# A change to a kernel

A Trainium2 kernel in raw Bass. Each change is traced through the code before it is run; then its result is given, and at the end why.

## The inputs

From the reference program:

~~~python
D_MODEL = 1024
BATCH = 1
SEQ = 512
DEPTH = 2
CHUNK = 64
Q_BLOCK = 128
EPS = 1e-6
ML_HEADS = 4
ML_HD = 256
ML_W = ML_HEADS * ML_HD
ML_CONV = 4
GLA_HEADS = 4
GLA_DK = 64
GLA_DV = 128
GLA_WK = GLA_HEADS * GLA_DK
GLA_W = GLA_HEADS * GLA_DV
GLA_RANK = 16
GLA_TAU = 16.0
DSA_HEADS = 4
DSA_HD = 128
DSA_W = DSA_HEADS * DSA_HD
IDX_HEADS = 8
IDX_DIM = 64
TOPK_MAX = 256
REL_BUCKETS = 32
REL_MAX_DIST = 128
D_MIX = ML_W + GLA_W + DSA_W
COLUMN_LAYOUT = (
    ('ml_q', ML_W), ('ml_k', ML_W), ('ml_v', ML_W), ('ml_o', ML_W), ('ml_z', ML_W),
    ('ml_i', ML_HEADS), ('ml_f', ML_HEADS),
    ('gla_q', GLA_WK), ('gla_k', GLA_WK), ('gla_v', GLA_W), ('gla_a', GLA_RANK), ('gla_r', GLA_W),
    ('dsa_q', DSA_W), ('dsa_k', DSA_W), ('dsa_v', DSA_W), ('dsa_z', DSA_W),
    ('idx_q', IDX_HEADS * IDX_DIM), ('idx_k', IDX_DIM), ('idx_w', IDX_HEADS),
)
N_IN = sum(width for _, width in COLUMN_LAYOUT)
DEPTH_2 = 1
RWKV_HEAD_DIM = 64
DECAY_LORA = 64
N_DIR = 2
def setup_inputs(seed=0):
    out = dict(first_inputs(seed))
    for name, value in second_inputs(seed + 1).items():
        if name != "x":
            out[name + "_2"] = value
    return out
def setup_inputs(seed=0):
    import zlib
    import numpy as np
    out = dict(_drawn_inputs(seed))
    spreads = {}
    factors = {'ml_conv_b': 6.492,
     'ml_b_i': 64.0,
     'ml_norm_g': 3.843,
     'gla_b_a': 8.0,
     'gla_norm_g': 6.122,
     'dsa_q_g': 8.0,
     'dsa_k_g': 8.0,
     'rel_bias': 5.349,
     'rwkv_w2_2': 22.35,
     'rwkv_a2_2': 8.0,
     'rwkv_k_k_2': 16.924,
     'rwkv_k_a_2': 3.056,
     'rwkv_ln_w_2': 15.224,
     'rwkv_ln_b_2': 64.0,
     'da_lq2_2': 3.403,
     'da_lk2_2': 6.97,
     'da_subln_w_2': 12.445,
     'norm_ple_2': 200.0,
     'da_lq1_2': 3.726,
     'da_lk1_2': 3.182,
     'norm_ffn_2': 3.507,
     'rwkv_r_k_2': 3.645}
    for name, (base, spread) in spreads.items():
        noise = np.random.default_rng([zlib.crc32(name.encode()), seed]).standard_normal(out[name].shape)
        drawn = base * np.exp(spread * noise) if base else spread * noise
        out[name] = jnp.asarray(drawn.astype(out[name].dtype))
    for name, factor in factors.items():
        out[name] = (out[name] * factor).astype(out[name].dtype)
    return out
~~~

## The kernel

This version passes the check below. Parts that the changes do not touch are left out, as marked.

~~~python
from contextlib import ExitStack, contextmanager
import math
import concourse.bass as bass
from concourse import mybir
F32 = mybir.dt.float32
F32R = mybir.dt.float32r
ALU = mybir.AluOpType
ACT = mybir.ActivationFunctionType
AX_X = mybir.AxisListType.X
P = 128
S = 512
T = S // P
# ... lines 13 to 26 left out
ML_H, ML_T = 4, 8
# ... lines 28 to 60 left out
        self.eng, self.sem, self.n = eng, sem, 0
    def op(self, ins):
        self.n += 1
        ins.then_inc(self.sem, 1)
# ... lines 65 to 81 left out
class Side:
    def __init__(self, names, tensor=None, scalar=None, vector=None):
        self.names, self.tensor, self.scalar, self.vector = names, tensor, scalar, vector
# ... lines 85 to 92 left out
    return Side([n for side in sides for n in side.names], run(0), run(1), run(2))
def turns(n):
    for _ in range(n):
        yield
# ... lines 97 to 103 left out
def product_stage(nc, m, weights, units, splits=(), all_first=False, side=None, banks=NB, norm=None, begun=None, begun_split=NSPLIT, ahead=(), late=(), held=(), stores=(), scaled=None, arrive=(), arrivals=None, constants=()):
# ... lines 105 to 113 left out
    bank, before, last_in = [], [], {}
# ... lines 115 to 131 left out
    side = side or Side([], *[(lambda eng, sem: iter(())) for _ in range(3)])
    loads = norm or ()
    with stage(nc, *side.names, *(arrivals.names if arrivals else ()), "loaded", "xn_ready", "mm_ready", "tile_free", "granule_used", "act_evac", "dve_evac", "dve_own", "high_ready", "low_ready", "x_high", "late", "stored",
# ... lines 135 to 220 left out
        def _(act):
            def high(g):
                if g >= loaded:
                    act.wait_ge(sem[f"raw{raw_of(g)}_loaded"], loads_of(g))
                act.activation(m.wh[:, split_of(g), :], m.raw[:, raw_of(g), :], ACT.Copy).then_inc(sem["high_ready"], 1)
# ... lines 226 to 234 left out
            for n, (x, h, l) in enumerate(splits[0:4] if scaled else ()):
                act.wait_ge(sem["xn_ready"], n + 1)
                act.activation(h, x, ACT.Copy).then_inc(sem["x_high"], 1)
# ... lines 238 to 241 left out
            for n, (x, h, l) in enumerate(splits):
# ... lines 243 to 246 left out
                act.activation(h, x, ACT.Copy).then_inc(sem["x_high"], 1)
# ... lines 248 to 265 left out
        def _(pool):
            for dst, value in constants:
                pool.memset(dst, value).then_inc(sem["constants_set"], 1)
            for g in range(split, to_split):
# ... lines 270 to 272 left out
                for part in (slice(0, GRAN // 2), slice(GRAN // 2, GRAN)):
                    pool.tensor_tensor(m.wl[:, split_of(g), part], m.raw[:, raw_of(g), part], m.wh[:, split_of(g), part].bitcast(F32),
                                       ALU.subtract).then_inc(sem["low_ready"], 1)
        @block.vector
        def _(dve):
# ... lines 278 to 282 left out
            if scaled:
                by, rstd, program = scaled
                lead = program(dve, sem)
                for n, (x, h, l) in enumerate(splits):
# ... lines 287 to 290 left out
                    if n:
                        x, h, l = splits[n - 1]
                        dve.wait_ge(sem["x_high"], n)
                        dve.tensor_tensor(l, x, h.bitcast(F32), ALU.subtract).then_inc(sem["x_low"], 1)
# ... lines 295 to 297 left out
                dve.tensor_tensor(l, x, h.bitcast(F32), ALU.subtract).then_inc(sem["x_low"], 1)
                for _ in lead:
                    pass
            for n, (x, h, l) in enumerate(() if scaled else splits):
                dve.wait_ge(sem["x_high"], n + 1)
                dve.tensor_tensor(l, x, h.bitcast(F32), ALU.subtract).then_inc(sem["x_low"], 1)
# ... lines 304 to 331 left out
def copy_to(dst, scale=None):
# ... lines 333 to 349 left out
def head_norms(nc, m, items, width, post, rs, eps=None):
    with stage(nc, "sq_ready", "sum_ready", "log_ready", "rstd_ready", "tile_done", "dve_own") as (block, sem):
        g = len(items[0])
        @block.scalar
        def _(act):
# ... lines 355 to 359 left out
            for i in range(len(items)):
                act.wait_ge(sem["sum_ready"], i + 1)
                act.activation(rs[:, i, :], m.ps[:, i % 8, :], ACT.Ln, bias=m.eps if eps is None else eps, scale=1.0 / width).then_inc(sem["log_ready"], 1)
            act.wait_ge(sem["log_ready"], len(items))
            for i in range(len(items)):
                act.activation(rs[:, i, :], rs[:, i, :], ACT.Exp, scale=-0.5).then_inc(sem["rstd_ready"], 1)
# ... lines 366 to 379 left out
def norm_side(m, name, items, width, post, squares, rs, bank, starts, ready, order):
    sq, total, log, rstd, own_n = (f"{name}_{n}" for n in ("sq", "sum", "log", "rstd", "own"))
# ... lines 382 to 394 left out
    def scalar(act, sem):
        turn = 0
        for i in range(len(items) + 1):
# ... lines 398 to 407 left out
            if i:
                act.wait_ge(sem[total], i)
                act.activation(rs[i - 1], m.ps[:, bank, :], ACT.Ln, bias=m.eps, scale=1.0 / width).then_inc(sem[log], 1)
# ... lines 411 to 414 left out
        for n, i in enumerate(order):
            if n and n % 4 == 0:
                yield
            act.activation(rs[i], rs[i], ACT.Exp, scale=-0.5).then_inc(sem[rstd], 1)
    def vector(dve, sem):
        own = Chain(dve, sem[own_n])
        yield from turns(starts[-1] + 3)
        for n, i in enumerate(order):
            if n and n % 4 == 0:
                yield
            dve.wait_ge(sem[rstd], n + 1)
# ... lines 426 to 430 left out
def split_side(name, items):
    high, low = f"{name}_high", f"{name}_low"
    def scalar(act, sem):
        turn = 0
        for turn_at, ready, x, h, l in items:
# ... lines 436 to 440 left out
            act.activation(h, x, ACT.Copy).then_inc(sem[high], 1)
        yield
    def vector(dve, sem):
        turn = 0
        for n, (turn_at, ready, x, h, l) in enumerate(items):
# ... lines 446 to 449 left out
            dve.tensor_tensor(l, x, h.bitcast(F32), ALU.subtract).then_inc(sem[low], 1)
        yield
    return Side([high, low], lambda pe, sem: iter(()), scalar, vector)
def arrival_sides(m, name, bank, gain, xn, squares):
    done, high, low, sq, added, total, log, rstd = (f"{name}_{n}" for n in ("xn", "high", "low", "sq", "added", "sum", "log", "rstd"))
    pairs = KD // 2
    def lead_scalar(act, sem):
# ... lines 457 to 459 left out
        def to_high(k):
            act.wait_ge(sem[done], k + 1)
            act.activation(m.x.high(k), xn[:, k, :], ACT.Copy).then_inc(sem[high], 1)
# ... lines 463 to 475 left out
    def lead_vector(dve, sem):
# ... lines 477 to 481 left out
        for k in range(KD):
# ... lines 483 to 485 left out
            dve.tensor_tensor(m.x.low(k), xn[:, k, :], m.x.high(k).bitcast(F32), ALU.subtract).then_inc(sem[low], 1)
# ... lines 487 to 497 left out
    def scalar(act, sem):
# ... lines 499 to 502 left out
        act.activation(m.tmp[:, 1, :], m.tmp[:, 0, :], ACT.Exp, scale=-0.5).then_inc(sem[rstd], 1)
    nothing = lambda eng, sem: iter(())
    return Side([], nothing, lead_scalar, lead_vector), Side([done, high, low, sq, added, total, log, rstd], tensor, scalar, nothing)
def renormalise_side(m, name, gain, xn, at, inner, jobs):
    done, high, low = (f"{name}_{n}" for n in ("again", "again_high", "again_low"))
    def scalar(act, sem):
        yield from turns(at + 3)
        for k in range(KD):
# ... lines 511 to 517 left out
            act.activation(m.x.high(k), xn[:, k, :], ACT.Copy).then_inc(sem[high], 1)
        yield
    def vector(dve, sem):
# ... lines 521 to 528 left out
        for k in range(KD):
# ... lines 530 to 532 left out
            dve.tensor_tensor(m.x.low(k), xn[:, k, :], m.x.high(k).bitcast(F32), ALU.subtract).then_inc(sem[low], 1)
        yield
    return Side([done, high, low], lambda pe, sem: iter(()), scalar, vector)
def scaled_side(m, name, bank, ends, counts, gain, xn, keep=None, loads=0):
    sq, taken, pair, total, log, rstd, done, high, low = (f"{name}_{n}" for n in ("sq", "taken", "pair", "sum", "log", "rstd", "xn", "high", "low"))
# ... lines 538 to 543 left out
    def scalar(act, sem):
        turn = 0
        for u in range(pairs):
# ... lines 547 to 554 left out
            for k in range(2 * u, 2 * u + 2):
                act.wait_ge(sem[done], k + 1)
                act.activation(m.x.high(k), xn[:, k % 4, :], ACT.Copy).then_inc(sem[high], 1)
# ... lines 558 to 561 left out
        act.activation(m.tmp[:, 1, :] if keep is None else keep, m.tmp[:, 0, :], ACT.Exp, scale=-0.5).then_inc(sem[rstd], 1)
        yield
    def vector(dve, sem):
        turn = 0
        for u in range(pairs):
# ... lines 567 to 584 left out
            for k in range(2 * u, 2 * u + 2):
                dve.wait_ge(sem[high], k + 1)
                dve.tensor_tensor(m.x.low(k), xn[:, k % 4, :], m.x.high(k).bitcast(F32), ALU.subtract).then_inc(sem[low], 1)
        yield
        dve.wait_ge(sem[rstd], 1)
# ... lines 590 to 593 left out
def embed_side(m, bank, ends, counts, act_jobs, gain, dst):
# ... lines 595 to 604 left out
    def scalar(act, sem):
# ... lines 606 to 622 left out
        act.activation(m.rs[:, 2, :], m.tmp[:, 0, :], ACT.Exp, scale=-0.5).then_inc(sem["fin_rstd"], 1)
        yield
    def vector(dve, sem):
        own = Chain(dve, sem["embed_own"])
# ... lines 627 to 649 left out
        for k in range(KD):
            dve.scalar_tensor_tensor(out=dst[:, k, :], in0=m.xT[:, k, :], scalar=gain[:, k:k + 1], in1=m.rs[:, 2, :],
                                     op0=ALU.mult, op1=ALU.mult).then_inc(sem["final"], 1)
        yield
    return Side(["fin_taken", "fin_sq", "fin_sum", "fin_log", "fin_rstd", "sigmoid_ready", "embedded", "embed_own", "final"],
                tensor, scalar, vector)
def conv_silu(m, i):
    cw, cb = m.c1("conv_w", 64), m.c1("conv_b", 16)
# ... lines 658 to 669 left out
def distance_bias_side(m, banks, vec, loads):
    bucket, rel, flip, halves = m.bias_bucket, m.bias_rel, m.bias_flip, m.rs[0:4, 1:3, 0:320]
    def tensor(pe, sem):
# ... lines 673 to 676 left out
        ins.then_inc(sem["vec_ready"], 1)
# ... lines 678 to 680 left out
        for h in range(DSA_H):
            if h >= 2:
                pe.wait_ge(sem["flipped"], h - 1)
            pe.matmul(m.ps[:, banks[h % 2], :], flip, m.bias_toep[:, h, :], start=True, stop=True).then_inc(sem["flip_ready"], 1)
            if h == 1:
                yield from turns(2)
# ... lines 687 to 692 stand in the diff
            act.activation(halves[:, a, :], m.ps[0:4, banks[a], 0:320], ACT.Copy).then_inc(sem["vec_copied"], 1)
        yield from turns(15)
        for h in range(DSA_H):
            act.wait_ge(sem["flip_ready"], h + 1)
            act.activation(m.bias_toep[:, h, :], m.ps[:, banks[h % 2], :], ACT.Copy).then_inc(sem["flipped"], 1)
            if h == 1:
                yield
        yield
    flat = vec.rearrange("h a n -> (h a n)")
    bounce = [(6, ("vec_copied", 2), vec, halves)]
# ... lines 703 to 709 stand in the diff
    zf, ab, lf, F, u, G = mlstm_rows(m)
    em = ab
    def vector(dve, sem):
        own = Chain(dve, sem["gates_dve"])
# ... lines 714 to 717 left out
        own.op(dve.tensor_scalar(zf, m.gate_f, m.c1("b_f", 1)[0:ML_H, :], None, ALU.add))
# ... lines 719 to 722 left out
        own.op(dve.scalar_tensor_tensor(out=lf, in0=zf, scalar=0.0, in1=lf, op0=ALU.min, op1=ALU.subtract))
        own.wait()
        own.op(dve.tensor_tensor_scan(F, m.all_ones[0:ML_H, :], lf, 0.0, ALU.mult, ALU.add))
        own.wait()
        yield
        own.op(dve.scalar_tensor_tensor(out=u, in0=m.gate_i, scalar=m.c1("b_i", 1)[0:ML_H, :], in1=F,
                                        op0=ALU.add, op1=ALU.subtract))
        own.wait()
        own.op(dve.tensor_tensor_scan(G, m.all_ones[0:ML_H, :], u, 0.0, ALU.mult, ALU.max))
# ... lines 732 to 737 stand in the diff
        own = Chain(act, sem["gates_act"])
        yield from turns(7)
        act.wait_ge(sem["z_ready"], 1)
        own.op(act.activation(lf, ab, ACT.Exp, scale=-1.0))
        own.wait()
# ... lines 743 to 748 stand in the diff
            act.wait_ge(sem["dve_evac"], dve_base + i + 1)
            own.op(act.activation(m.ml_qk[:, i, :], m.ml_qk[:, i, :], ACT.Silu))
            if i % 2:
                yield
                yield
    def tensor(pe, sem):
# ... lines 755 to 757 left out
        for j in range(T):
            last = pe.matmul(m.ps[:, bank, j * ML_H:(j + 1) * ML_H], u[:, j * P:(j + 1) * P], m.ident[0:ML_H, 0:ML_H],
                             start=True, stop=True)
        last.then_inc(sem["u_turned"], 1)
    return Side(["gates_dve", "gates_act", "z_ready", "log_ready", "u_ready", "u_turned"], tensor, scalar, vector)
def mlstm_last(m, bank, start):
    den, em, scale = m.ps[0:ML_H, 5, :], m.rows[0:ML_H, 1, :], m.rs[0:ML_H, 2, :]
    def vector(dve, sem):
        own = Chain(dve, sem["last_own"])
        own.op(dve.scalar_tensor_tensor(out=scale, in0=den, scalar=-1.0, in1=em, op0=ALU.mult, op1=ALU.max))
# ... lines 768 to 778 left out
    return Side(["last_own", "den_ready"], tensor, lambda act, sem: iter(()), vector)
def mlstm_side(m, after, act_jobs, dve_jobs, flips=0):
    q, k, v = m.ml_q, m.ml_k, m.ml_v
    zf, ab, lf, F, u, G = mlstm_rows(m)
    sbank, rbank = (6, 1, 2), (7, 0)
    steps = [(h, j) for h in range(ML_H) for j in range(T)]
    def tensor(pe, sem):
# ... lines 786 to 789 left out
                pe.wait_ge(sem["ml_w_ready"], n - 2)
            for kk in range(2):
                last = pe.matmul(m.ps[:, sbank[n % 3], 0:S - j * P], k[:, 2 * h + kk, j * P:(j + 1) * P],
                                 q[:, 2 * h + kk, j * P:S], start=(kk == 0), stop=(kk == 1))
            last.then_inc(sem["ml_qk_ready"], 1)
# ... lines 795 to 810 stand in the diff
        if flips:
            pe.wait_ge(sem["flipped"], flips)
        scores(1)
        for n, (h, j) in enumerate(steps):
            if n + 2 < len(steps):
                scores(n + 2)
            if j == 1 and h + 1 < ML_H:
                head_rows(h + 1)
            pe.wait_ge(sem["ml_w_ready"], n + 1)
            w = m.tmp[:, 2 + n % 2, 0:S - j * P]
# ... lines 821 to 827 stand in the diff
                sums(h - 1)
        sums(ML_H - 1)
    def scalar(act, sem):
        yield from turns(after)
        def numerators(h):
            act.wait_ge(sem["ml_num_done"], T * (h + 1))
            act.activation(m.yT[:, 2 * h:2 * h + 2, :], m.ps[:, 3:5, :], ACT.Copy).then_inc(sem["ml_num_copied"], 1)
        for n, (h, j) in enumerate(steps):
            act.wait_ge(sem["ml_arg_ready"], n + 1)
            a = m.tmp[:, n % 2, 0:S - j * P]
            act.activation(a, a, ACT.Exp, scale=-1.0).then_inc(sem["ml_exp_ready"], 1)
            if h and j == 0:
                numerators(h - 1)
        numerators(ML_H - 1)
    def vector(dve, sem):
        yield from turns(after)
        own = Chain(dve, sem["ml_dve_own"])
        def arguments(n):
            h, j = steps[n]
            if j == 0:
                dve.wait_ge(sem["ml_rows_ready"], h + 1)
            a = m.tmp[:, n % 2, 0:S - j * P]
            if n >= 2:
# ... lines 851 to 858 stand in the diff
        for n, (h, j) in enumerate(steps):
            if n + 1 < len(steps):
                arguments(n + 1)
            a = m.tmp[:, n % 2, 0:S - j * P]
# ... lines 863 to 874 left out
            if j:
                total = m.rs[:, h % 2, (j - 1) * P:S - P]
# ... lines 877 to 885 left out
    return Side(["ml_rows_ready", "ml_qk_ready", "ml_arg_ready", "ml_exp_ready", "ml_w_ready", "ml_num_done", "ml_sum_ready", "ml_sum_used",
                 "ml_num_copied", "ml_dve_own"], tensor, scalar, vector)
def mlstm_norm(m, bank, start):
    gn = m.c1("ml_norm", 8)
    rstd = m.rs[0:ML_H, 2, :]
    def tensor(pe, sem):
# ... lines 892 to 908 stand in the diff
        for h in range(ML_H):
            act.wait_ge(sem["dve_evac"], 2 * h + 2)
            if h:
                act.wait_ge(sem["ml_sum"], h)
            for e in range(2):
                act.activation(m.ml_squares[:, e, :], m.yT[:, 2 * h + e, :], ACT.Square).then_inc(sem["ml_sq"], 1)
            yield from turns(2)
# ... lines 916 to 929 stand in the diff
                x, g = m.yT[:, 2 * h + e, :], gn[:, 2 * h + e:2 * h + e + 1]
                ins = dve.scalar_tensor_tensor(out=x, in0=x, scalar=g, in1=m.ps[:, bank, :], op0=ALU.mult, op1=ALU.mult)
# ... lines 932 to 938 stand in the diff
    ktok, attn, state = m.gla_ktok, m.gla_attn, m.gla_state
    A, B = (m.ps[:, b, :] for b in banks[0:2])
    o = [m.ps[:, b, :] for b in banks[2:6]]
    AB = (A, B)
    gn = m.c1("gla_norm", 4)
    def tensor(pe, sem):
# ... lines 945 to 951 stand in the diff
            pe.wait_ge(sem["scaled"], 2 * i + 2)
            for t in range(T):
                ins = pe.transpose(AB[i][:, t * P:(t + 1) * P], k[:, i, t * P:(t + 1) * P], m.ident)
            ins.then_inc(sem["gla_tr_ready"], 1)
# ... lines 956 to 1003 left out
        for h in range(GLA_H):
# ... lines 1005 to 1009 left out
            pe.matmul(AB[h % 2], m.ones, z[:, h % 2, :] if h < 2 else ek[:, h % 2, :], start=True, stop=True).then_inc(sem["gla_sum"], 1)
    def vector(dve, sem):
        own = Chain(dve, sem["gla_dve"])
# ... lines 1013 to 1064 left out
    def scalar(act, sem):
        own = Chain(act, sem["gla_act"])
# ... lines 1067 to 1074 left out
        for i in range(2):
            act.wait_ge(sem["gla_cum_ready"], i + 1)
            act.activation(ek[:, i, :], eq[:, i, :], ACT.Exp, scale=-1.0 / 16).then_inc(sem["gla_exp_ready"], 1)
            act.wait_ge(sem["gla_exp_ready"], 2 * i + 1)
            act.activation(eq[:, i, :], eq[:, i, :], ACT.Exp, scale=1.0 / 16).then_inc(sem["gla_exp_ready"], 1)
        yield
        for i in range(2):
            act.wait_ge(sem["gla_tr_ready"], i + 1)
            act.activation(ktok[:, i, :], AB[i], ACT.Copy).then_inc(sem["copied"], 1)
# ... lines 1084 to 1088 left out
        for h in range(GLA_H):
# ... lines 1090 to 1092 left out
            act.activation(m.gla_rs[:, h, :], AB[h % 2], ACT.Ln, bias=m.eps, scale=1.0 / 128).then_inc(sem["gla_log"], 1)
        yield
        act.wait_ge(sem["gla_log"], GLA_H)
        for h in range(GLA_H):
            act.activation(m.gla_rs[:, h, :], m.gla_rs[:, h, :], ACT.Exp, scale=-0.5).then_inc(sem["gla_rstd"], 1)
# ... lines 1098 to 1109 left out
        own.op(dve.scalar_tensor_tensor(out=x, in0=x, scalar=(qg if i < DSA_H else kg), in1=rstd, op0=ALU.mult, op1=ALU.mult))
# ... lines 1111 to 1146 left out
        own = Chain(dve, sem["idx_own"])
# ... lines 1148 to 1172 left out
def topk_side(m):
    off = m.dsa_off
    def vector(dve, sem):
        own = Chain(dve, sem["topk_own"])
# ... lines 1177 to 1194 left out
    return Side(["topk_own"], lambda pe, sem: iter(()), lambda act, sem: iter(()), vector)
def dsa_side(m, banks):
    q, k, v, off = m.dsa_q, m.dsa_k, m.dsa_v, m.dsa_off
    sbank, tbank, obank = (m.ps[:, b, :] for b in banks)
    scale = 128 ** -0.5
# ... lines 1200 to 1233 left out
        own = Chain(dve, sem["dsa_own"])
# ... lines 1235 to 1267 left out
    def scalar(act, sem):
        for g in range(N + 3):
# ... lines 1270 to 1279 left out
            if 0 <= n:
# ... lines 1281 to 1285 left out
                act.activation(m.probT[:, 0:t + 1, t * P:(t + 1) * P], src, ACT.Copy).then_inc(sem["tr_copied"], 1)
# ... lines 1287 to 1303 left out
        own.op(dve.scalar_tensor_tensor(out=o[:, 1:S], in0=ps[:, 0:S - 1], scalar=mp[:, i:i + 1], in1=o[:, 1:S],
                                        op0=ALU.mult, op1=ALU.add))
# ... lines 1306 to 1309 left out
def rwkv_keys_side(m, banks, base=0):
# ... lines 1311 to 1315 left out
    def vector(dve, sem):
        own = Chain(dve, sem["keys_own"])
        yield from turns(3)
        for d, (sg, a, cum, ex, ex_in, ex_neg) in enumerate(temps):
# ... lines 1320 to 1322 left out
            if d == 0:
                dve.tensor_tensor(ex, cum, sg, ALU.subtract).then_inc(sem["first_ex_ready"], 1)
# ... lines 1325 to 1368 left out
    def scalar(act, sem):
# ... lines 1370 to 1387 left out
        for i in range(4):
            act.activation(m.tmp[:, i, :], m.tmp[:, i, :], ACT.Exp, scale=-0.5, bias=m.ten_ln2).then_inc(sem["inv_ready"], 1)
        yield
        for d, (sg, a, cum, ex, ex_in, ex_neg) in enumerate(temps):
            act.wait_ge(sem["first_ex_ready"], d + 1)
            act.activation(ex_in, cum, ACT.Exp, scale=-RATE).then_inc(sem["first_exp_ready"], 1)
            act.activation(ex_neg, cum, ACT.Exp, scale=RATE).then_inc(sem["first_exp_ready"], 1)
            act.activation(ex, ex, ACT.Exp, scale=-RATE).then_inc(sem["first_exp_ready"], 1)
            yield
        yield from turns(1)
        for t in range(T):
            act.wait_ge(sem["values_turned"], t + 1)
            act.activation(m.rw_vtok[:, t, :], m.ps[:, banks[t], :], ACT.Copy).then_inc(sem["values_done"], 1)
# ... lines 1401 to 1436 left out
        self.d, self.bank = d, 4 * d
# ... lines 1438 to 1485 left out
def rwkv_stage(nc, m, ahead):
# ... lines 1487 to 1494 left out
    with stage(nc, "dve_own", "pool_own", "lora_ready", "turn_ready", "sig_ready", "gs_ready", "s_ready", "yi_ready", "yi_taken",
# ... lines 1496 to 1710 left out
        def _(act):
# ... lines 1712 to 1716 left out
            def exponentials(i, w):
                act.wait_ge(sem[f"ex_ready{w.d}"], i)
                act.activation(w.ex_in, w.cum, ACT.Exp, scale=-RATE).then_inc(sem[f"exp_ready{w.d}"], 1)
                act.activation(w.ex_neg, w.cum, ACT.Exp, scale=RATE).then_inc(sem[f"exp_ready{w.d}"], 1)
                act.activation(w.sg, w.ex, ACT.Exp, scale=-RATE).then_inc(sem[f"exp_ready{w.d}"], 1)
            def turned(i, n):
# ... lines 1723 to 1730 left out
                act.activation(dst, src, ACT.Copy).then_inc(sem[f"tok_ready{w.d}"], 1)
            def keyed_values(i, w):
# ... lines 1733 to 1735 left out
                act.activation(dst, src, ACT.Copy).then_inc(sem[f"bv_copied{w.d}"], 1)
# ... lines 1737 to 1751 left out
            def ahead_high(part):
                act.wait_ge(sem["ahead0_loaded"], 16)
                act.activation(m.wh[:, AHEAD_AT % NSPLIT, part], m.raw[:, AHEAD_AT % NRAW, part], ACT.Copy).then_inc(sem["high_ready"], 1)
            for i in range(PER):
# ... lines 1756 to 1761 left out
                for n in range(1, LAST + 1):
                    for w in ways:
                        act.wait_ge(sem[f"xt_ready{w.d}"], (LAST + 1) * i + n)
                        act.activation(w.MT, m.ps[:, w.bank + 3, :], ACT.Copy).then_inc(sem[f"mt_ready{w.d}"], 1)
# ... lines 1766 to 1771 left out
                for w in ways:
# ... lines 1773 to 1775 left out
                    if i + 1 < PER:
                        g = w.g.rearrange("q (p n) -> q p n", p=2)
                        act.activation(g, m.ps[:, w.bank + 2:w.bank + 4, 256:S], ACT.Copy).then_inc(sem[f"g_copied{w.d}"], 1)
# ... lines 1779 to 1782 left out
                act.activation(y, m.ps[:, 0:2, 0:256].rearrange("q p (t n) -> q p t n", n=64), ACT.Copy).then_inc(sem["y_taken0"], 1)
                for w in ways:
                    if w.d:
                        act.wait_ge(sem["y_taken1"], i + 1)
                    if i + 1 < PER:
                        h = w.h.rearrange("q (p n) -> q p n", p=2)
                        act.activation(h, m.ps[:, w.bank:w.bank + 2, 256:S], ACT.Copy).then_inc(sem[f"h_copied{w.d}"], 1)
            ahead_high(slice(0, S))
        @block.gpsimd
        def _(pool):
# ... lines 1793 to 1803 left out
            def sums(i, w):
                pool.wait_ge(sem[f"scan_ready{w.d}"], i)
                if w.d == 0:
                    pool.tensor_tensor(w.sg, w.cum, w.sg, ALU.subtract).then_inc(sem["ex_ready0"], 1)
# ... lines 1808 to 1844 left out
            for n, part in enumerate((slice(S, GRAN), slice(0, S))):
                pool.wait_ge(sem["high_ready"], n + 1)
                pool.tensor_tensor(m.wl[:, AHEAD_AT % NSPLIT, part], m.raw[:, AHEAD_AT % NRAW, part], m.wh[:, AHEAD_AT % NSPLIT, part].bitcast(F32),
                                   ALU.subtract).then_inc(sem["low_ready"], 1)
        @block.vector
        def _(dve):
            own = Chain(dve, sem["dve_own"])
            eye = every(m.eye64)
# ... lines 1853 to 1906 left out
            for i in range(PER):
                for w in ways:
# ... lines 1909 to 1912 left out
                    dve.tensor_tensor(ch(w.M), eye, ch(w.M), ALU.subtract).then_inc(sem[f"m_ready{w.d}"], 1)
                for n in range(1, LAST + 1):
# ... lines 1915 to 1919 left out
                    for w in ways:
                        if n < LAST:
                            dve.wait_ge(sem[f"x_ready{w.d}"], (LAST - 1) * i + n)
                            dve.wait_ge(sem[f"m_ready{w.d}"], LAST * i + n)
                            dve.tensor_tensor(by_turns(w.M), by_turns(w.M), two_banks(m, w), ALU.subtract).then_inc(sem[f"m_ready{w.d}"], 1)
                        else:
                            dve.wait_ge(sem[f"xt_ready{w.d}"], (LAST + 1) * (i + 1))
                            dve.wait_ge(sem[f"mt_ready{w.d}"], (LAST + 1) * i + n)
                            dve.tensor_tensor(w.MT, w.MT, m.ps[:, w.bank + 3, :], ALU.subtract).then_inc(sem[f"mt_ready{w.d}"], 1)
# ... lines 1929 to 1951 left out
def rwkv_finish_side(m, bank):
# ... lines 1953 to 2001 left out
    def scalar(act, sem):
# ... lines 2003 to 2013 left out
        for i in range(4):
            act.activation(m.tmp[:, i, :], m.tmp[:, i, :], ACT.Exp, scale=-0.5).then_inc(sem["y_rstd"], 1)
        yield
    def vector(dve, sem):
        own = Chain(dve, sem["finish_own"])
# ... lines 2019 to 2060 left out
    return Side(["gs_ready", "s_ready", "yi_ready", "yi_taken", "mean_ready", "d_ready", "y_sq", "var_ready", "var_log", "y_rstd",
                 "rk_ready", "bonus_ready", "bonus_taken", "gate_in", "gate_ready", "rw_done", "finish_own"], tensor, scalar, lambda dve, sem: iter(())), vector
LAMBDA0 = 0.8 - 0.6 * math.exp(0.0)
ROPE_AT, DIFF_AT = 8, 11
def diff_side(m, banks, qk_jobs):
    q, k, v = m.da_q, m.da_k, m.da_v
    scale = 64 ** -0.5
# ... lines 2068 to 2122 left out
    def scalar(act, sem):
        yield from turns(ROPE_AT + 1)
        act.wait_ge(sem["lam_sum"], 1)
        act.activation(m.cols[:, 10:12], tbank[:, 0:2], ACT.Exp).then_inc(sem["lam_exp"], 1)
        yield from turns(DIFF_AT - ROPE_AT - 1)
        for g in range(END):
# ... lines 2129 to 2137 left out
            if 0 <= n < N:
# ... lines 2139 to 2142 left out
                act.activation(m.probT[:, :, t * P:(t + 1) * P], by_tile(tbank), ACT.Copy).then_inc(sem["tr_copied"], 1)
# ... lines 2144 to 2149 left out
            if n >= 0 and steps[n][1] == T - 1:
# ... lines 2151 to 2154 left out
                act.activation(m.da_rstd[h], m.da_rstd[h], ACT.Exp, scale=-0.5).then_inc(sem["head_rstd"], 1)
            yield
    def vector(dve, sem):
        own = Chain(dve, sem["diff_own"])
# ... lines 2159 to 2179 left out
        def low(h):
            dve.tensor_tensor(m.da_parts.low(h), m.da_y[:, h, :], m.da_parts.high(h).bitcast(F32),
                              ALU.subtract).then_inc(sem["da_parts"], 1)
        for g in range(END):
# ... lines 2184 to 2219 left out
            if g == N - 1:
                for i in range(4):
                    dve.tensor_tensor(m.rw_parts.low(i), m.rw_y[:, i, :], m.rw_parts.high(i).bitcast(F32),
                                      ALU.subtract).then_inc(sem["rw_parts"], 1)
# ... lines 2224 to 2237 left out
    return Side(["perm_ready", "turned", "lam_in", "lam_sum", "lam_exp", "diff_own", "qk_ready", "neg_ready", "exp_ready",
# ... lines 2239 to 2242 left out
def build(nc, w_first, w_second, small1, small2, consts, rel, xT, pT, vec_scratch, out, tap=None):
    m = Memory()
    STAGES[0] = 0
    with ExitStack() as ctx:
        def sb(name, shape):
            return ctx.enter_context(nc.sbuf_tensor(name, shape, F32))
        m.xT = sb("xT_sb", [P, KD, S])
        at = nc.sbuf_base
        work = sb("work", [P, WORK, S])
        def parts(name, first, tiles):
            t = nc.alloc_sbuf_tensor_at(name, [P, tiles, S], F32R, offset=at + first * S * 4)
            return t
        def parts_at(name, offset, tiles):
            return nc.alloc_sbuf_tensor_at(name, [P, tiles, S], F32R, offset=offset)
# ... lines 2257 to 2262 left out
        arena_at = nc.sbuf_base
        arena = sb("arena", [P, ARENA, S])
        m.arena = arena
        bh = nc.alloc_sbuf_tensor_at("arena_parts", [P, ARENA, S], F32R, offset=arena_at)
        def into(tiles, dst):
            return [(tiles[:, k, :], dst.high(k), dst.low(k)) for k in range(tiles.shape[1])]
        tmp_at = nc.sbuf_base
        m.tmp = sb("tmp", [P, 4, S])
# ... lines 2271 to 2280 stand in the diff
        m.c2 = lambda n, w: small[:, C2[n]:C2[n] + w]
        m.ident, m.ones, m.halves, m.causal = (base[:, n * P:(n + 1) * P] for n in range(4))
# ... lines 2283 to 2289 stand in the diff
        m.ml_qk = arena[:, 0:16, :]
        m.ml_q, m.ml_k = arena[:, 0:8, :], arena[:, 8:16, :]
        m.ml_v = arena[:, 16:24, :].rearrange("p (t a) n -> p t (a n)", a=2)
        m.rows = arena[:, 38:44, :]
        m.gate_i, m.gate_f = arena[0:ML_H, 44, :], arena[0:ML_H, 45, :]
        m.u_tok = m.cols[:, 0:16]
        m.ml_squares = arena[:, 28:30, :]
        m.gate_rows = m.pick[32:64, :]
# ... lines 2298 to 2335 left out
        m.rw_states = rs[:, 0:2, :].rearrange("p a n -> p (a n)")
# ... lines 2337 to 2379 left out
        def second_and_next(layer, begun, after, weights_after, gain, xn, loads, side_after, keep=None, ahead=()):
# ... lines 2381 to 2432 left out
        bias_in = [(base[:, 0:P], consts[:, 0:P]), (base[:, 2 * P:5 * P], consts[:, 2 * P:5 * P]),
                   (base[:, 5 * P:5 * P + 2 * S], consts[:, CC["reset"]:CC["reset"] + 2 * S]),
                   (m.bias_bucket, consts[0:32, CC["bucket"]:CC["bucket"] + 640].rearrange("p (a n) -> p a n", a=2)),
                   (m.bias_rel, rel), (m.bias_flip, consts[:, CC["flip"]:CC["flip"] + P])]
# ... lines 2437 to 2443 stand in the diff
        product_stage(nc, m, weights, units, side=together(first_sum, again, distances, first_sides(constants_in=len(bias_in)),
                                    mlstm_side(m, granules(units), count(units, "act"), count(units, "dve"), flips=DSA_H)), banks=4, ahead=second_weights(0)[:NRAW],
                      norm=[small_in[0][1]], arrive=[small_in[0][0]] + [(m.xT[:, k, :], xT[k, :, :]) for k in range(KD)] + ones, arrivals=arrivals, constants=scalars,
                      late=[(3, ("low_ready", 2), *load) for load in bias_in] + bounce)
        begun = len(weights)
        for layer in range(DEPTH - 1):
            units, weights = first_products(layer + 1)
            begun = second_and_next(layer, begun, units, weights, m.c1("norm_g", 8), m.normed, small_in[layer + 1], first_sides,
# ... lines 2452 to 2466 left out
        def gated_add(f):
            total, g = m.da_gates[:, f, :], m.da_gates[:, 8 + f, :]
            def go(e, ps, own):
# ... lines 2470 to 2475 left out
                return e.tensor_tensor(m.merged.low(f), total, m.merged.high(f).bitcast(F32), ALU.subtract)
            return dict(dve=go)
        cols = features(m.x, lambda i: arena[:, i, :], 8, copy_to) + tokens(m.x, m.da_v, 1)
# ... lines 2479 to 2493 left out
        rstd = m.tmp[:, 1, :]
# ... lines 2495 to 2539 left out
def lay_out(inputs):
# ... lines 2541 to 2563 left out
    for layer in range(DEPTH):
# ... lines 2565 to 2582 left out
        def put(dst, table, name, x):
            x = np.asarray(x).reshape(-1, P).T
            dst[:, table[name]:table[name] + x.shape[1]] = x
# ... lines 2586 to 2610 left out
    s2 = np.zeros((P, N2), f32)
    for name, key in (("norm_mix", "norm_mix_2"), ("mu_prev", "shift_mu_prev_2"), ("mu_next", "shift_mu_next_2"),
# ... lines 2613 to 2615 left out
        put(s2, C2, name, a[key][0])
    put(s2, C2, "norm_final", a["norm_final_2"])
# ... lines 2618 to 2623 left out
    return {
        "w_first": np.stack(first), "w_second": np.stack(second), "small1": np.stack(small1), "small2": s2,
        "consts": constants(), "rel": np.ascontiguousarray(a["rel_bias"]),
        "xT": np.ascontiguousarray(a["x"][0].T.reshape(KD, P, S)),
        "pT": np.ascontiguousarray(a["p_2"][0, 0].T.reshape(2, P, S)),
    }
def constants():
    import numpy as np
    c = np.zeros((P, NC), np.float32)
    p, x = np.arange(P)[:, None], np.arange(P)[None, :]
    same = (p // CHUNK) == (x // CHUNK)
    def put(name, v):
        c[0:v.shape[0], CC[name]:CC[name] + v.shape[1]] = v
    put("ident", p == x)
    put("flip", p == P - 1 - x)
    put("ones", np.ones((P, P)))
    put("halves", same)
    put("causal", p <= x)
    put("chunk_incl_f", same & (p <= x))
    row, col = np.arange(P)[:, None] % CHUNK, np.arange(CHUNK)[None, :]
    for name, mask in (("cincl_f", row <= col), ("cincl_b", row >= col), ("cstrict_f", row < col), ("cstrict_b", row > col)):
        put(name, mask)
    def levels(s, l):
        return np.concatenate([((s // (2 * b)) == (l // (2 * b))) & ((s // b) + 1 == (l // b)) for b in (1, 2, 4, 8, 16, 32)], 1)
    put("clevel_f", levels(row, col))
# ... lines 2649 to 2655 stand in the diff
    large = 8 + (np.log(nf / np.float32(8)) / np.float32(math.log(16)) * np.float32(8)).astype(np.int32)
    bucket = np.where(rel > 0, 16, 0) + np.where(n < 8, n, np.minimum(large, 15))
    put("bucket", np.arange(32)[:, None] == bucket[None, :])
    inv = np.float32(500000.0) ** (-np.arange(0, 16, 2, dtype=np.float32) / np.float32(16))
    ang = (np.arange(S, dtype=np.float32)[:, None] * inv[None, :]).T
    cos, sin, perm = np.ones((P, S)), np.zeros((P, S)), np.zeros((P, P))
    for half in range(2):
        for j in range(8):
            lo, hi = 64 * half + j, 64 * half + 8 + j
            cos[lo] = cos[hi] = np.cos(ang[j])
            sin[lo], sin[hi] = -np.sin(ang[j]), np.sin(ang[j])
            perm[hi, lo] = perm[lo, hi] = 1.0
    put("rope_cos", cos)
    put("rope_sin", sin)
    put("rope_perm", perm)
    return c
def kernel(**inputs):
    import numpy as np
# ... lines 2674 to 2678 left out
    vec = nc.dram_tensor("distance_bias", (DSA_H, 2, 320), F32, kind="Internal").ap()
# ... lines 2680 to 2682 left out
    got = np.asarray(r.results[0]["outT"])
    return np.ascontiguousarray(got.reshape(D, S).T).reshape(1, S, D)
~~~

## The check

Each version is built for the chip and then run in the instruction-level simulator with its race detector on. The run must end, and the outputs must be finite and agree with the reference within bounds. A version can fail by a data race, a semaphore race, a deadlock, NaN or inf, wrong values, a read of memory that it has not written, or a refusal by the build. The simulator fills memory that was never written with NaN and refuses most reads of bytes that still belong to an earlier tile.

## Change 1, to the kernel above

~~~diff
--- before.py
+++ after.py
@@ -687,6 +687,7 @@
     def scalar(act, sem):
         yield
         act.wait_ge(sem["late"], 16 * loads)
+        act.activation(m.spread_pick, m.pick, ACT.Copy).then_inc(sem["picked"], 1)
         yield from turns(3)
         act.wait_ge(sem["vec_ready"], 1)
         for a in range(2):
@@ -703,7 +704,7 @@
     for h in range(DSA_H):
         src = bass.AP(tensor=flat.tensor, offset=flat.offset + h * 640, ap=[[1, P], [1, S]])
         bounce.append((9, ("late", 16 * (loads + 1)), m.bias_toep[:, h, :], src))
-    return Side(["vec_ready", "vec_copied", "flip_ready", "flipped"], tensor, scalar, lambda dve, sem: iter(())), bounce
+    return Side(["vec_ready", "vec_copied", "flip_ready", "flipped", "picked"], tensor, scalar, lambda dve, sem: iter(())), bounce
 def mlstm_rows(m):
     return (m.rows[0:ML_H, n, :] for n in range(6))
 def mlstm_gates(m, bank, jobs_before_qk, dve_base=0):
@@ -732,6 +733,8 @@
         own.wait()
         dve.tensor_tensor(em, F, G, ALU.add).then_inc(sem["u_ready"], 1)
         yield from turns(3)
+        dve.wait_ge(sem["gates_act"], 2)
+        own.op(dve.tensor_tensor(m.spread_rows[32:32 + ML_H, :], G, m.spread_rows[0:ML_H, :].bitcast(F32), ALU.subtract))
         dve.wait_ge(sem["u_turned"], 1)
         own.op(dve.tensor_copy(m.u_tok, m.ps[:, bank, 0:T * ML_H]))
     def scalar(act, sem):
@@ -743,6 +746,7 @@
         act.activation(lf, lf, ACT.Ln, bias=1.0).then_inc(sem["log_ready"], 1)
         yield from turns(4)
         act.wait_ge(sem["u_ready"], 1)
+        own.op(act.activation(m.spread_rows[0:ML_H, :], G, ACT.Copy))
         own.op(act.activation(em, em, ACT.Exp, scale=-1.0))
         yield from turns(2)
         for i in range(16):
@@ -795,16 +799,18 @@
         def head_rows(h):
             if h >= 2:
                 pe.wait_ge(sem["ml_arg_ready"], T * (h - 1))
-            pe.matmul(m.ps[:, rbank[h % 2], :], m.pick[0:ML_H, h * P:(h + 1) * P], G, start=True, stop=True).then_inc(sem["ml_rows_ready"], 1)
+            pe.matmul(m.ps[:, rbank[h % 2], :], m.spread_pick[:, h * P:(h + 1) * P], m.spread_rows, start=True, stop=True).then_inc(sem["ml_rows_ready"], 1)
         def sums(h):
             pe.wait_ge(sem["ml_sum_ready"], h + 1)
-            pe.matmul(m.ps[0:ML_H, 5, P:S], m.one_column[:, 3 - h:7 - h], m.rs[:, h % 2, 0:S - P], start=False,
+            pe.matmul(m.ps[:, 5, P:S], m.one_column[:, 3 - h:P + 3 - h], m.rs[:, h % 2, 0:S - P], start=False,
                       stop=(h == ML_H - 1)).then_inc(sem["ml_sum_used"], 1)
         pe.wait_ge(sem["u_ready"], 1)
-        pe.wait_ge(sem["gates_dve"], 7)
+        pe.wait_ge(sem["gates_dve"], 8)
         pe.wait_ge(sem["relu_ready"], (T - 1) * IDX_H)
+        if flips:
+            pe.wait_ge(sem["picked"], 1)
         head_rows(0)
-        pe.wait_ge(sem["gates_act"], 18)
+        pe.wait_ge(sem["gates_act"], 19)
         scores(0)
         pe.wait_ge(sem["act_evac"], act_jobs)
         pe.wait_ge(sem["dve_evac"], dve_jobs)
@@ -821,7 +827,7 @@
             if h and j == 0:
                 pe.wait_ge(sem["ml_num_copied"], h)
             if j == 0:
-                pe.matmul(m.ps[0:ML_H, 5, 0:P], m.one_column[:, 3 - h:7 - h], w[:, 0:P], start=(h == 0), stop=False)
+                pe.matmul(m.ps[:, 5, 0:P], m.one_column[:, 3 - h:P + 3 - h], w[:, 0:P], start=(h == 0), stop=False)
             pe.matmul(m.ps[:, 3, j * P:S], v[:, j, h * 256:h * 256 + P], w, start=(j == 0), stop=(j == T - 1))
             pe.matmul(m.ps[:, 4, j * P:S], v[:, j, h * 256 + P:h * 256 + 256], w, start=(j == 0), stop=(j == T - 1)).then_inc(sem["ml_num_done"], 1)
             if h and j == 1:
@@ -851,8 +857,8 @@
                 dve.wait_ge(sem["ml_w_ready"], n - 1)
             dve.tensor_scalar(a, m.ps[:, rbank[h % 2], j * P:S], m.u_tok[:, j * ML_H + h:j * ML_H + h + 1], 0.0,
                               ALU.subtract, ALU.max).then_inc(sem["ml_arg_ready"], 1)
-        dve.wait_ge(sem["gates_dve"], 7)
-        dve.wait_ge(sem["gates_act"], 18)
+        dve.wait_ge(sem["gates_dve"], 8)
+        dve.wait_ge(sem["gates_act"], 19)
         if flips:
             dve.wait_ge(sem["flipped"], flips)
         arguments(0)
@@ -892,17 +898,15 @@
         yield from turns(2 * start + 3)
         pe.wait_ge(sem["qk_log"], 2 * DSA_H)
         for h in range(ML_H):
-            for e in range(2):
-                pe.wait_ge(sem["ml_sq"], 2 * h + e + 1)
-                ins = pe.matmul(m.ps[0:ML_H, bank, :], m.one_column[:, 3 - h:7 - h], m.ml_squares[:, e, :],
-                                start=(h + e == 0), stop=(h + e == ML_H))
-            ins.then_inc(sem["ml_sum"], 1)
+            pe.wait_ge(sem["ml_pair"], h + 1)
+            pe.matmul(m.ps[:, bank, :], m.one_column[:, 3 - h:P + 3 - h], m.ml_squares[:, 0, :],
+                      start=(h == 0), stop=(h == ML_H - 1)).then_inc(sem["ml_sum"], 1)
             yield from turns(4)
         for h in range(ML_H):
-            pe.wait_ge(sem["ml_rstd"], 1)
+            pe.wait_ge(sem["ml_low"], 1)
             if h:
                 pe.wait_ge(sem["ml_spread_read"], h)
-            pe.matmul(m.ps[:, bank, :], m.pick[0:ML_H, h * P:(h + 1) * P], rstd, start=True, stop=True).then_inc(sem["ml_spread"], 1)
+            pe.matmul(m.ps[:, bank, :], m.spread_pick[:, h * P:(h + 1) * P], m.spread_rows, start=True, stop=True).then_inc(sem["ml_spread"], 1)
             yield from turns(2)
     def scalar(act, sem):
         yield from turns(start)
@@ -916,14 +920,21 @@
         act.wait_ge(sem["ml_total"], 1)
         act.activation(rstd, rstd, ACT.Ln).then_inc(sem["ml_log"], 1)
         act.wait_ge(sem["ml_log"], 1)
+        act.activation(m.spread_rows[0:ML_H, :], rstd, ACT.Exp, scale=-0.5).then_inc(sem["ml_rstd"], 1)
         act.activation(rstd, rstd, ACT.Exp, scale=-0.5).then_inc(sem["ml_rstd"], 1)
     def vector(dve, sem):
-        yield from turns(start + 2 * ML_H)
+        yield from turns(start)
+        for h in range(ML_H):
+            dve.wait_ge(sem["ml_sq"], 2 * h + 2)
+            dve.tensor_tensor(m.ml_squares[:, 0, :], m.ml_squares[:, 0, :], m.ml_squares[:, 1, :], ALU.add).then_inc(sem["ml_pair"], 1)
+            yield from turns(2)
         dve.wait_ge(sem["den_ready"], 1)
         dve.wait_ge(sem["ml_sum"], ML_H)
         dve.scalar_tensor_tensor(out=rstd, in0=m.ps[0:ML_H, bank, :], scalar=1.0 / 256, in1=rstd, op0=ALU.mult,
                                  op1=ALU.add).then_inc(sem["ml_total"], 1)
         yield from turns(2)
+        dve.wait_ge(sem["ml_rstd"], 2)
+        dve.tensor_tensor(m.spread_rows[32:32 + ML_H, :], rstd, m.spread_rows[0:ML_H, :].bitcast(F32), ALU.subtract).then_inc(sem["ml_low"], 1)
         for h in range(ML_H):
             dve.wait_ge(sem["ml_spread"], h + 1)
             for e in range(2):
@@ -932,7 +943,7 @@
             ins.then_inc(sem["ml_spread_read"], 1)
             yield
         dve.wait_ge(sem["ml_spread_read"], ML_H)
-    return Side(["ml_sq", "ml_sum", "ml_total", "ml_log", "ml_rstd", "ml_spread", "ml_spread_read"], tensor, scalar, vector)
+    return Side(["ml_sq", "ml_pair", "ml_sum", "ml_total", "ml_low", "ml_log", "ml_rstd", "ml_spread", "ml_spread_read"], tensor, scalar, vector)
 def gla_side(m, banks, qkv_jobs, act_jobs):
     q, k, v = m.gla_q, m.gla_k, m.gla_v
     eq, ek, z = m.gla_w[:, 0:2, :], m.gla_w[:, 2:4, :], m.gla_w[:, 4:6, :]
@@ -945,7 +956,7 @@
         pe.wait_ge(sem["o_taken"], DSA_H)
         pe.wait_ge(sem["ml_spread_read"], ML_H)
         for i in range(2):
-            ins = pe.matmul(AB[i], m.c1("w_a", 256)[32:64, i * P:(i + 1) * P], m.gate_rows, start=True, stop=True)
+            ins = pe.matmul(AB[i], m.c1("w_a", 256)[:, i * P:(i + 1) * P], m.pick, start=True, stop=True)
         ins.then_inc(sem["gla_z_ready"], 1)
         yield from turns(7)
         for i in range(2):
@@ -2271,10 +2282,15 @@
         rs_at = nc.sbuf_base
         rs = sb("rs", [P, 3, S])
         m.rs = rs
+        spread_at = nc.sbuf_base
+        m.spread = sb("spread", [P, 2, S])
+        spread = nc.alloc_sbuf_tensor_at("spread_parts", [P, 2, S], F32R, offset=spread_at)
+        m.spread_rows, m.spread_pick = spread[:, 0, :], spread[:, 1, :]
         m.cols = sb("cols", [P, 32])
         base = sb("base", [P, 5 * P + 2 * S])
         small = sb("small", [P, max(N1, N2)])
         scal = sb("scal", [P, 4])
+        m.one_column = sb("one_column", [P, P + 3])
         m.eps, m.gn_eps, m.sub_eps, m.ten_ln2 = (scal[:, n:n + 1] for n in range(4))
         m.ps = ctx.enter_context(nc.psum_tensor("ps", [P, 8, S], F32))
         m.c1 = lambda n, w: small[:, C1[n]:C1[n] + w]
@@ -2283,7 +2299,6 @@
         m.chunk_incl_f = base[:, 4 * P:5 * P]
         m.reset, m.pick = (base[:, 5 * P + n * S:5 * P + (n + 1) * S] for n in range(2))
         m.all_ones = rs[:, 0, :]
-        m.one_column = m.cols[:, 24:31]
         m.normed = arena[:, 8:16, :]
         m.yT = arena[:, 30:46, :]
         m.bias_toep = arena[:, 46:50, :]
@@ -2437,7 +2452,7 @@
         distances, bounce = distance_bias_side(m, (4, 5), vec_scratch, len(bias_in))
         ones = [(m.ones, consts[:, P:2 * P])]
         scalars = [(m.eps, EPS), (m.gn_eps, 64e-5), (m.sub_eps, 1e-5), (m.ten_ln2, 10 * math.log(2.0))]
-        scalars += [(m.one_column[:, n:n + 1], float(n == 3)) for n in range(7)]
+        scalars += [(m.one_column[:, 0:3], 0.0), (m.one_column[:, 3:4], 1.0), (m.one_column[:, 4:P + 3], 0.0), (m.spread[:, 0, :], 0.0)]
         units, weights = first_products(0)
         arrivals, first_sum = arrival_sides(m, "next", 7, m.c1("norm_g", 8), m.normed, arena[:, 0:8, :])
         again = renormalise_side(m, "next", m.c1("norm_g", 8), m.normed, 0, 2, 4)
@@ -2649,7 +2664,7 @@
     put("clevel_b", levels(col, row))
     put("reset", np.tile((np.arange(S) % CHUNK != 0)[None, :], (P, 1)))
     put("eye64", np.tile((np.arange(P)[:, None] % 64) == np.arange(64)[None, :], (1, 1)))
-    put("pick", np.repeat(np.eye(4), P, axis=1))
+    put("pick", np.repeat(np.tile(np.eye(4), (9, 1)) * ((np.arange(36) % 32) < 4)[:, None], P, axis=1))
     rel = np.arange(640) - 511
     n = np.abs(rel)
     nf = np.maximum(n, 1).astype(np.float32)
~~~

### Trace

1. The diff, hunk by hunk.
- `distance_bias_side` scalar: new ScalarE Copy `m.pick` → `m.spread_pick`, increments new semaphore `picked`; name added to the Side.
- `mlstm_gates` vector: new wait `gates_act` ≥ 2 and new `tensor_tensor` into `m.spread_rows[32:36]`.
- `mlstm_gates` scalar: new Copy `G` → `m.spread_rows[0:4]`, on the `gates_act` chain.
- `mlstm_side` tensor: `head_rows` uses `spread_pick` and `spread_rows`; `sums` and the `j == 0` matmul write 128 partitions of bank 5; waits 7→8, 18→19; new wait on `picked`.
- `mlstm_side` vector: waits 7→8, 18→19.
- `mlstm_norm`: one matmul a head behind `ml_pair`; spread matmul behind `ml_low`; new Exp into `spread_rows[0:4]`; new VectorE add and subtract; names added.
- `gla_side`: the `w_a` matmul contracts over 128 partitions against `m.pick`.
- `build`: new `spread` [128, 2, 512] with an F32R alias, `one_column` [128, 131], new memsets.
- `constants`: `pick` has 36 rows.

2. The constant `pick`. `np.tile(np.eye(4), (9, 1))` is 36 × 4. The mask `(arange(36) % 32) < 4` keeps rows 0–3 and 32–35. Row 32 + i is `eye` row i. After the repeat the shape is 36 × 512, and rows 36–127 are zero from `np.zeros`. The second `bias_in` load covers `reset` and `pick` on all 128 partitions. So `head_rows(h)` gives `spread_rows[h] + spread_rows[32 + h]`, high plus low, provided the other rows are finite. The memset `(m.spread[:, 0, :], 0.0)` zeroes them.

3. Does the copy of `pick` see the constant? It stands after `act.wait_ge(sem["late"], 16 * loads)` with `loads = len(bias_in)` = 5, so the wait is for 80. The first bounce DMA waits on `vec_copied` ≥ 2, which ScalarE raises later, so only the five loads can make up 80. `m.gate_rows = m.pick[32:64, :]` is overwritten by a product evacuation whose lines are left out, so its place relative to this copy cannot be traced. `head_rows(0)` waits on `picked` ≥ 1 when `flips` is 4; in the second layer `spread_pick` is unchanged from the first stage.

4. The `gates_act` count. The chain runs Exp of `ab` (1), then the Ln, which increments `log_ready` only, then the new Copy (2), Exp of `em` (3), and 16 Silus (4 to 19). The old total was 1 + 1 + 16 = 18 and the new one is 19, as the waits say. `gates_act` ≥ 2 therefore means the high part is written. The Copy reads `G` after `u_ready`, which the add of `F` and `G` raises after `own.wait()` on the scan.

5. The `gates_dve` count. The subtract goes in before the `u_tok` copy, so the last op moves from 7 to 8. `head_rows(0)` waits for 8, which covers both the subtract and the copy. No cycle forms: the Copy needs `u_ready`, raised by VectorE before its new wait.

6. Operands of the new subtract in `mlstm_gates`. `G` is `m.rows[0:4, 5, :]`, starting at partition 0. The second input `m.spread_rows[0:4]` also starts at partition 0. The Trainium skill, "VectorE: DVE Perf Modes", says the back end compares the start partitions of the SBUF inputs and refuses when they differ, and that the hang needs two inputs in different quadrants. Both inputs start at 0, so neither rule applies. The output starts at 32, a quadrant start; the same page's held model treats an output in another quadrant as a case that makes the instruction wait. The `mlstm_norm` subtract has the same form, with `rstd = m.rs[0:4, 2, :]`.

7. Bank 5. `one_column` has 1.0 in column 3 and zeros elsewhere. Head 0 slices columns 3:131, so the one is at output partition 0. Head 2 slices 1:129, partition 2. Head 3 slices 0:128, partition 3. All slices lie inside 131 columns and the three memsets cover 0:3, 3:4 and 4:131. The head 0 matmul with `start=True` now writes four quadrants. By the Trainium skill, "PSUM — Partial Sum Buffer", it clears the written-bits of the whole bank on those quadrants. `sums(0)` on columns 128:512 then overwrites, and later heads add. `den` still reads partitions 0:4. The distance side uses bank 5 on all partitions; `pe.wait_ge(sem["flipped"], flips)` precedes the loop and closes that.

8. The squares in `mlstm_norm`. For h = 0 ScalarE writes both squares (`ml_sq` 1, 2). VectorE waits for 2 and adds (`ml_pair` 1). TensorE waits for 1 and multiplies with `start=True` (`ml_sum` 1). For h = 1 ScalarE waits `ml_sum` ≥ 1 before it overwrites either square, and that follows both the add and the matmul. For h = 3 the values are `ml_sq` 8, `ml_pair` 4, `ml_sum` 4, with `stop` set. The dropped `ml_sq` waits on TensorE are carried by `ml_pair`. VectorE now blocks at turns `start`, `start + 2` and so on, the turns in which ScalarE emits the squares after `dve_evac` ≥ 2h + 2. Whether those evacuations are emitted earlier in VectorE's stream depends on the interleaving lines, which are left out. The total of turns before `den_ready` stays `start + 8`.

9. The two Exps in `mlstm_norm`. After `act.wait_ge(sem["ml_log"], 1)` come:
`act.activation(m.spread_rows[0:ML_H, :], rstd, ACT.Exp, ...)`, which reads `rstd`, and
`act.activation(rstd, rstd, ACT.Exp, ...)`, which writes `rstd`, with no wait between them.
Is this write after a read on one engine ordered? The kernel meets the same shape in `gla_side`: the Exp that reads `eq` into `ek` is followed by `act.wait_ge(sem["gla_exp_ready"], 2 * i + 1)` before the in-place Exp of `eq`. That wait exists only to finish the read before the overwrite. The new pair has no `ml_rstd` ≥ 1 wait. The Trainium skill, "ScalarE: Activation LUTs", says back-to-back ACTIVATEs overlap by about 93 ns, so the second starts before the first ends. Both touch partitions 0:4, columns 0:512 of `rs[:, 2]`. No semaphore orders the read against the write, in either layer.

10. What follows the pair. VectorE waits `ml_rstd` ≥ 2, subtracts, and raises `ml_low`. TensorE waits for it, which also covers the read of `bank` behind `ml_total`. The overwrite of `spread_rows` comes a stage after `head_rows` read it.

11. The `w_a` matmul. It now contracts over all 128 rows of `w_a` and `m.pick`. Rows 0–3 of `pick` hold ones, so the result is kept only if `w_a` is zero there, and rows 64–127 of `pick` are zero. The lines of `lay_out` that fill `w_a` are left out.

12. Space and dtypes. Growth is 4096 + 524 bytes a partition; the total cannot be formed. The memset of `m.spread[:, 0, :]` is under the F32 name while the matmul reads the F32R alias of the same bytes. The wait on `constants_set` is left out; the Trainium skill does not say how the build treats such an alias.

13. Weighing. Counts, slices and operand partitions close. The items in steps 3, 8, 11 and 12 rest on unseen lines. The printed fault is step 9: an unordered read and overwrite of `rstd` on ScalarE, present on every schedule, and guarded by an explicit wait where the kernel has the same pattern. The forecast is a data race in `mlstm_norm` of the first layer.

Verdict before the run: it fails with a data race (chance of passing: 36 in 100).

### Result

The version read memory that it had not written, or went out of bounds.

~~~text
RuntimeError: Attempt to read data for sbuf tensor spread_parts_54 (id: 17) accessed memory that's potentially conflicting with
  - spread (line 2259, 
~~~

## Trying a fix

Step 12 names the alias: `(m.spread[:, 0, :], 0.0)` writes under `spread`, allocated in `sb` (line 2259), while matmuls read `spread_parts_54`. Rows 4–31 and 36–127 get no alias write. The message, cut after that line number, needs zeros written through `m.spread_rows`.

~~~diff
--- before.py
+++ after.py
@@ -688,5 +688,7 @@
         yield
         act.wait_ge(sem["late"], 16 * loads)
+        act.activation(m.spread_rows, m.pick, ACT.Copy).then_inc(sem["picked"], 1)
         act.activation(m.spread_pick, m.pick, ACT.Copy).then_inc(sem["picked"], 1)
+        act.wait_ge(sem["picked"], 2)
         yield from turns(3)
         act.wait_ge(sem["vec_ready"], 1)
@@ -809,5 +811,5 @@
         pe.wait_ge(sem["relu_ready"], (T - 1) * IDX_H)
         if flips:
-            pe.wait_ge(sem["picked"], 1)
+            pe.wait_ge(sem["picked"], 2)
         head_rows(0)
         pe.wait_ge(sem["gates_act"], 19)
@@ -2453,5 +2455,5 @@
         ones = [(m.ones, consts[:, P:2 * P])]
         scalars = [(m.eps, EPS), (m.gn_eps, 64e-5), (m.sub_eps, 1e-5), (m.ten_ln2, 10 * math.log(2.0))]
-        scalars += [(m.one_column[:, 0:3], 0.0), (m.one_column[:, 3:4], 1.0), (m.one_column[:, 4:P + 3], 0.0), (m.spread[:, 0, :], 0.0)]
+        scalars += [(m.one_column[:, 0:3], 0.0), (m.one_column[:, 3:4], 1.0), (m.one_column[:, 4:P + 3], 0.0)]
         units, weights = first_products(0)
         arrivals, first_sum = arrival_sides(m, "next", 7, m.c1("norm_g", 8), m.normed, arena[:, 0:8, :])
~~~

Every write of `spread` now goes through the F32R alias. `pick` is zero outside rows 0–3 and 32–35, and both groups are overwritten before `head_rows(0)`. The wait for `picked` 2 should order the copy before the write of `G`, which stands at a later turn. Left-out waits on `constants_set` likely follow the shorter list. The unordered Exp pair of step 9 and the overwrite of `m.gate_rows` in step 3 remain as risks. Chance of passing: 68 in 100.

The patched version passed the check.

The run confirms that the padding was refused for its writer's name, and the values agree; the chip was not run. By the printed code the old memset put the same zeros in these bytes, so the patch only quiets the check and mends no fault shown for a chip: the zeros of `pick` now come through the alias. It gives up the independent memset, so the padding waits on `late` and costs ScalarE one more copy. The pause on `picked` was not tested alone. `scalars` is another place to mend. The forecast guessed at left-out `constants_set` waits.

## Why change 1 failed

The check refuses most reads under one tensor's name of bytes that still belong to another, even when addresses and values are right. Before the change `head_rows` contracted only the four rows of `G` with `m.pick[0:ML_H, ...]`, with no padding to zero. The bytes hold zeros after the old memset too, so by the code only the checker objects (chip not run).

The trace in hindsight. Step 12 reached the place but treated the alias as a question for the build and left it open, and step 13 filed it under "unseen lines". The allocation, the memset and the matmul are all printed, and the check states that most reads of bytes of an earlier tile are refused. Counting the 120 partitions never written under `spread_parts` would have decided it. Step 2 accepted the memset without asking under which name it wrote. Steps 2 and 3 also miscounted `bias_in`, without effect on the result: it has six entries, so the wait on `late` is for 96, not 80, and the load of `reset` and `pick` is the third, not the second. Step 13 was therefore wrong to say that the counts close.

Step 9 took the two Exps on `rstd` for an unordered read and overwrite, and step 13 forecast from them a race on every schedule. The patched version leaves that pair unchanged and passes, so the detector does not report it. The 93 ns overlap is a timing figure and does not show that the second Exp overwrites elements before the first has read them, and the `gla_side` wait was only an analogy. Even as a fault it would come after `head_rows(0)`.

To carry over. When a change lays a second tensor over the same SBUF bytes with `alloc_sbuf_tensor_at`, list for each read under the alias which of its bytes, over all its partitions, were last written under that same name. Padding zeroed only under the other name is refused by the simulator in most reads, the matmul's here among them.
